# A change to a kernel

A Trainium2 kernel in raw Bass. Each change is traced through the code before it is run; then its result is given, and at the end why.

## The inputs

From the reference program:

~~~python
D_MODEL = 2048
BATCH = 1
SEQ = 256
DEPTH = 2
N_HEADS = 32
HEAD_DIM = 64
SWA_KV_HEADS = 4
SWA_WINDOW = 128
Q_BLOCK = 128
NSA_KV_HEADS = 4
CMP_LEN = 32
CMP_STRIDE = 16
CMP_HIDDEN = 512
SEL_LEN = 64
SEL_TOPK = 16
NSA_WINDOW = 512
D_FF = 5632
CONV_WIDTH = 3
RMS_EPS = 1e-6
MASK_VALUE = -1e30
FORCE_VALUE = 1e30
N_MIXERS = 2
N_SWA_LAYERS = (DEPTH + 1) // 2
N_NSA_LAYERS = DEPTH // 2
SWA_IN = N_HEADS * HEAD_DIM + 2 * SWA_KV_HEADS * HEAD_DIM
NSA_IN = N_HEADS * HEAD_DIM + 6 * NSA_KV_HEADS * HEAD_DIM + 3 * N_HEADS
F32 = jnp.float32
kernel_name = 'hybrid_swa_sink_nsa_convffn'
_drawn_inputs = setup_inputs
def setup_inputs(seed: int = 0) -> dict:
    key = jax.random.key(seed)
    ks = iter(jax.random.split(key, 32))
    def rnd(shape, scale):
        return jax.random.normal(next(ks), shape, jnp.float32) * scale
    HD = N_HEADS * HEAD_DIM
    return {
        'x': rnd((BATCH, SEQ, D_MODEL), 1.0),
        'norm_g': 1.0 + rnd((DEPTH, 4, D_MODEL), 0.02),
        'swa_w_in': rnd((N_SWA_LAYERS, D_MODEL, SWA_IN), D_MODEL ** -0.5),
        'swa_b_in': rnd((N_SWA_LAYERS, SWA_IN), 0.02),
        'swa_sinks': rnd((N_SWA_LAYERS, N_HEADS), 0.5),
        'swa_w_o': rnd((N_SWA_LAYERS, HD, D_MODEL), HD ** -0.5),
        'swa_b_o': rnd((N_SWA_LAYERS, D_MODEL), 0.02),
        'nsa_w_in': rnd((N_NSA_LAYERS, D_MODEL, NSA_IN), D_MODEL ** -0.5),
        'nsa_cmp_pe': rnd((N_NSA_LAYERS, 2, CMP_LEN, HEAD_DIM), 0.1),
        'nsa_cmp_w1': rnd((N_NSA_LAYERS, 2, CMP_LEN * HEAD_DIM, CMP_HIDDEN), (CMP_LEN * HEAD_DIM) ** -0.5),
        'nsa_cmp_b1': rnd((N_NSA_LAYERS, 2, CMP_HIDDEN), 0.02),
        'nsa_cmp_w2': rnd((N_NSA_LAYERS, 2, CMP_HIDDEN, HEAD_DIM), CMP_HIDDEN ** -0.5),
        'nsa_cmp_b2': rnd((N_NSA_LAYERS, 2, HEAD_DIM), 0.02),
        'nsa_w_o': rnd((N_NSA_LAYERS, HD, D_MODEL), HD ** -0.5),
        'ffn_w_gate': rnd((DEPTH, D_MODEL, D_FF), D_MODEL ** -0.5),
        'ffn_w_up': rnd((DEPTH, D_MODEL, D_FF), D_MODEL ** -0.5),
        'ffn_conv_w': rnd((DEPTH, CONV_WIDTH, D_FF), CONV_WIDTH ** -0.5),
        'ffn_conv_b': rnd((DEPTH, D_FF), 0.02),
        'ffn_w_down': rnd((DEPTH, D_FF, D_MODEL), D_FF ** -0.5),
    }
def setup_inputs(seed=0):
    import zlib
    import numpy as np
    out = dict(_drawn_inputs(seed))
    spreads = {}
    factors = {'nsa_cmp_b1': 6.862, 'nsa_cmp_b2': 4.131, 'ffn_conv_b': 3.557}
    for name, (base, spread) in spreads.items():
        noise = np.random.default_rng([zlib.crc32(name.encode()), seed]).standard_normal(out[name].shape)
        drawn = base * np.exp(spread * noise) if base else spread * noise
        out[name] = jnp.asarray(drawn.astype(out[name].dtype))
    for name, factor in factors.items():
        out[name] = (out[name] * factor).astype(out[name].dtype)
    return out
~~~

## The kernel

This version passes the check below. Parts that the changes do not touch are left out, as marked.

~~~python
from contextlib import ExitStack
import numpy as np
import concourse.bass as bass
from concourse import mybir
F32 = mybir.dt.float32
F32R = mybir.dt.float32r
ALU = mybir.AluOpType
ACT = mybir.ActivationFunctionType
P = 128
S = 256
D = 2048
F = 5632
HD = 64
NH = 32
GROUPS = 4
HPG = NH // GROUPS
KT = D // P
FT = F // P
UNIT = 512
UT = UNIT // P
NF = F // UNIT
CK = 2
CW = CK * UNIT
RING = 4
CH = KT // CK
CHF = FT // CK
WINDOW = 128
CMP_LEN, CMP_STRIDE = 32, 16
NC = (S - CMP_LEN) // CMP_STRIDE + 1
EPS = 1e-6
FAR = 1e30
# ... lines 32 to 37 stand in the diff
LAG = 3
def first_chunk(u):
    longer = min(max(u - DN0, 0), 4) + min(max(u - DN1, 0), 4)
    return CH * u + (CHF - CH) * longer
CHUNKS = first_chunk(UNITS)
# ... lines 43 to 49 stand in the diff
    at = [[] for _ in range(CH * UT)]
    for s in range(steps):
        at[lo + s * (hi - lo) // (steps - 1)].append(s)
    return at
def build_program(nc, x, gains, stream, b_in, b_o, sinks, conv, pe, b1, w2, b2k, b2v, w_gates, out):
    with ExitStack() as ctx:
        def sb(name, shape, dt=F32, c=ctx):
            return c.enter_context(nc.sbuf_tensor(name, [P] + shape if isinstance(shape, list) else shape, dt))
        def sem(name):
            return ctx.enter_context(nc.semaphore(name))
        sets = [ctx.enter_context(nc.psum_tensor(f"set{i}", [P, UT, 512], F32)) for i in range(2)]
        ps_scores = [sets[1][:, 0, :], sets[1][:, 1, :]]
        ps_turned = sets[1][:, 2, :]
        ps_o = sets[1][:, 3, :]
# ... lines 64 to 71 left out
        ident = sb("ident", [P])
# ... lines 73 to 82 left out
        b2k_sb = sb("b2k_sb", [1])
# ... lines 84 to 103 left out
        with ExitStack() as c:
# ... lines 105 to 111 left out
            with ExitStack() as c2:
                qg = sb("qg", [UT, S], F32, c2)
            with ExitStack() as c2:
                block_f = sb("block_f", [KT, GROUPS * NC], F32, c2)
            sb("hold_q", [UT * S], F32, c)
            k_raw = sb("k_raw", [2, 2, S], F32, c)
            v_raw = sb("v_raw", [2, 2, S], F32, c)
            k_dup = sb("k_dup", [2, GROUPS, S], F32, c)
            v_nat = sb("v_nat", [2, TT, S], F32, c)
            k_g = sb("k_g", [2, S], F32, c)
# ... lines 122 to 136 stand in the diff
                turned = sb("turned", [2, CAUSAL], F32, c2)
            with ExitStack() as c2:
                wg_raw = sb("wg_raw", [KT, 96], F32, c2)
            sb("hold_s", [(4 + LAG) * CAUSAL], F32, c)
            neg_max = sb("neg_max", [2, TT], F32, c)
            sums = sb("sums", [2, TT], F32, c)
            sink_e = sb("sink_e", [2, TT], F32, c)
            total = sb("total", [2, TT], F32, c)
# ... lines 145 to 153 stand in the diff
        const_in, late_in, filled = sem("const_in"), sem("late_in"), sem("filled")
        x_in = [sem(f"x_in{q}") for q in range(4)]
        prepared = sem("prepared")
        x_ready, sq_ready, sq_used, mean_ready = sem("x_ready"), sem("sq_ready"), sem("sq_used"), sem("mean_ready")
        root_ready, rnorm_ready = sem("root_ready"), sem("rnorm_ready")
        hf_ready, h_hi_ready, h_ready = sem("hf_ready"), sem("h_hi_ready"), sem("h_ready")
        y_sq_ready, sq_sum_ready, y_scaled = sem("y_sq_ready"), sem("sq_sum_ready"), sem("y_scaled")
        k_dup_ready, v_turned, v_ready = sem("k_dup_ready"), sem("v_turned"), sem("v_ready")
        staged, bias_ready = sem("staged"), sem("bias_ready")
        scores_ready, scores_read, exp_ready = sem("scores_ready"), sem("scores_read"), sem("exp_ready")
        total_ready, recip_ready, probs_ready = sem("total_ready"), sem("recip_ready"), sem("probs_ready")
        probs_turned, turned_copied = sem("probs_turned"), sem("turned_copied")
        o_ready, o_hi_ready, o_read = sem("o_ready"), sem("o_hi_ready"), sem("o_read")
        cw_ready, conv_step, gate_ready = sem("cw_ready"), sem("conv_step"), sem("gate_ready")
        hid_f, hid_hi, hid_ready = sem("hid_f"), sem("hid_hi"), sem("hid_ready")
        block_built, block_hi, block_ready = sem("block_built"), sem("block_hi"), sem("block_ready")
        cmp_h_ready, cleared = sem("cmp_h_ready"), sem("cleared")
# ... lines 171 to 176 stand in the diff
        N_CONST = 11
        def items_before(layer, g=0):
# ... lines 179 to 185 stand in the diff
        def set_of(u):
            if u in (KV0, KC1, KW1, WV1):
                return 1
            if Q0 <= u <= O0 or Q1 <= u <= O1 or u in (KS1, WK1):
                return 0
            base = next(b for b in (DN1, FF1, O1, DN0, FF0, O0) if u >= b)
            return (u - base) % 2
# ... lines 193 to 214 left out
        def _(pool):
            nc.gpsimd.memset(ones[:], 1.0).then_inc(filled, 1)
            nc.gpsimd.memset(eps[:], EPS).then_inc(filled, 1)
            nc.gpsimd.memset(ident[:], 0.0).then_inc(filled, 1)
            pool.wait_ge(filled, 3)
            nc.gpsimd.affine_select(out=ident[:], in_=ident[:], compare_op=ALU.not_equal, fill=1.0, base=0,
                                    pattern=[[-1, P]], channel_multiplier=1).then_inc(filled, 1)
            pool_sem = [0]
            made = sem("made")
            def step(ins):
                pool_sem[0] += 1
                ins.then_inc(made, 1)
                pool.wait_ge(made, pool_sem[0])
            def causal(t, window):
                step(nc.gpsimd.affine_select(out=t[:, 0:P], in_=t[:, 0:P], compare_op=ALU.is_ge, fill=FAR,
                                             base=0, pattern=[[-1, P]], channel_multiplier=1))
                last = nc.gpsimd.affine_select(out=t[:, P:], in_=t[:, P:], compare_op=ALU.is_ge, fill=FAR,
                                               base=P, pattern=[[-1, S]], channel_multiplier=1)
                if window:
                    step(last)
                    last = nc.gpsimd.affine_select(out=t[:, P:], in_=t[:, P:], compare_op=ALU.is_ge, fill=FAR,
                                                   base=WINDOW - 1 - P, pattern=[[1, S]], channel_multiplier=-1)
                return last
            def bias_tables(layer):
                step(nc.gpsimd.iota(dist[:, 0:P], pattern=[[-1, P]], base=0, channel_multiplier=1,
                                    allow_small_or_imprecise_dtypes=True))
                step(nc.gpsimd.iota(dist[:, P:], pattern=[[-1, S]], base=P, channel_multiplier=1,
                                    allow_small_or_imprecise_dtypes=True))
                for i in range(HPG):
                    slope = float(np.exp2(np.float32(-8.0 * (i + 1) / NH)))
# ... lines 245 to 260 stand in the diff
                cp(k_g[:, 0, :], k_dup[:, 0, g, :]).then_inc(staged, 1)
                cp(v_g[:, 0, :, :], v_nat[:, 0, :, bass.ds(g * HD, HD)]).then_inc(staged, 1)
                if layer == 0:
                    cp(sinks_g[:], sinks_sb[:, bass.ds(g * HPG, HPG)]).then_inc(staged, 1)
                    cp(neg_sinks_g[:], neg_sinks[:, bass.ds(g * HPG, HPG)]).then_inc(staged, 1)
# ... lines 266 to 274 stand in the diff
                bias_tables(layer)
                pool.wait_ge(k_dup_ready, 1 if layer == 0 else 3)
                pool.wait_ge(v_ready, 1 if layer == 0 else 3)
                if layer == 0:
# ... lines 279 to 286 stand in the diff
                    for n, (i, kind) in enumerate(items):
                        if kind == "sel":
# ... lines 289 to 295 stand in the diff
                pool.wait_ge(chunk_used, first_chunk(ff))
                nc.gpsimd.tensor_copy(cw[:].rearrange("p a b -> p (a b)"), conv_sb[:, layer, 0, :]).then_inc(cw_ready, 1)
                with pool.Fori(1, NF) as f:
                    pool.wait_ge(conv_step, f * 3 + layer * 3 * NF)
# ... lines 300 to 302 left out
        def _(pe):
            mm = nc.tensor.matmul
            def chunk(c, last_c, g, slot, u, rhs, width, kt0, at, tile_before=None):
                w = width
                for t in range(UT):
# ... lines 308 to 314 left out
                    for j in range(CK):
                        cols = slice(j * UNIT + t * P, j * UNIT + (t + 1) * P)
                        first, final = c == 0 and j == 0, c == last_c and j == CK - 1
# ... lines 318 to 357 left out
            def attention(layer, u_q, g, last):
                items = attention_items(layer)
                ib = items_before(layer) + g * len(items)
                pairs = 16 * layer + 4 * g
                at = attention_slots(layer, last)
                def scores(s):
                    i, kind = items[s]
                    hp = slice((i % 2) * HD, (i % 2) * HD + HD)
                    if s == 0:
                        pe.wait_ge(evacuated, u_q)
                        pe.wait_ge(staged, staged_after(layer, g))
                    if s >= 2:
                        pe.wait_ge(scores_read, ib + (s - 1))
# ... lines 371 to 378 stand in the diff
                        ins = mm(b[:, P:CAUSAL], q[:, P:S], k, start=True, stop=True)
                    ins.then_inc(scores_ready, 1)
                def turn(s):
                    kind = items[s][1]
                    pe.wait_ge(probs_ready, ib + (s + 1))
                    if s >= 1:
                        pe.wait_ge(turned_copied, ib + s)
# ... lines 386 to 393 stand in the diff
                    ins.then_inc(probs_turned, 1)
# ... lines 395 to 411 stand in the diff
                        if LAG <= s < len(items) + LAG:
                            turn(s - LAG)
                        if s < len(items):
                            scores(s)
                        if LAG + 1 <= s < len(items) + LAG + 1:
                            outputs(s - LAG - 1)
                return before
            def turn_values(which, b):
                for tt in range(TT):
                    for f in range(2):
                        ins = nc.tensor.transpose(sets[1][:, b, tt * S + f * P:tt * S + (f + 1) * P],
                                                  v_raw[:, which, f, tt * P:(tt + 1) * P], ident[:])
# ... lines 424 to 429 stand in the diff
                        pe.wait_ge(evacuated, UT * (KV0 + 1))
                        turn_values(0, 0)
                        return
                    pe.wait_ge(evacuated, UT * (WV1 + 1))
# ... lines 434 to 461 left out
            for layer in range(2):
# ... lines 463 to 469 left out
                else:
# ... lines 471 to 473 left out
                    unit(KW1, hs)
                    for n, u in enumerate((WK1, WV1)):
                        pe.wait_ge(block_ready, n + 1)
                        unit(u, blocks[n][:].rearrange("p k a b -> p k (a b)"), width=GROUPS * NC)
# ... lines 478 to 484 stand in the diff
                    unit(q0 + 1, hs, lp=(g, CH, UT), tile_before=attention(layer, g * UT + UT * (q0 + 1), g, False))
                def o_waits(c):
                    if c >= 6:
                        pe.wait_ge(o_read, 1 + 16 * layer + CK * c + 2)
                    elif c == 0:
                        pe.wait_ge(o_read, 1 + 16 * layer + 12)
                g = GROUPS - 1
# ... lines 492 to 515 left out
        def _(act):
            A = nc.scalar.activation
# ... lines 518 to 521 left out
            for h in range(2):
                half_p = slice(h * HD, (h + 1) * HD)
                act.dma_start(pe_sb[half_p], pe).then_inc(const_in, 16)
                act.dma_start(b2k_sb[half_p, :], b2k).then_inc(const_in, 16)
            act.dma_start(b2v_sb[0:1, :], b2v).then_inc(const_in, 16)
            def split(g0, more=0, turn=0):
# ... lines 528 to 531 left out
                A(whi[:, slot, :], raw[:, slot, :], ACT.Copy).then_inc(hi_ready, 1)
            def loop_terms(lp):
                return (lp[0] * lp[1], lp[0] * (lp[1] // RING * 16), lp[0] * lp[2]) if lp else (0, 0, 0)
            def unit_first_half(u, lp=None, bias_of=None, scale=1.0, width=S):
# ... lines 536 to 539 left out
                if bias_of is None:
                    if scale == 1.0:
                        A(half[:, st, :, 0:width], sets[st][:, :, 0:width], ACT.Copy).then_inc(half_ready, UT)
                    else:
                        for t in range(UT):
                            A(half[:, st, t, :], sets[st][:, t, 0:S], ACT.Copy, scale=scale).then_inc(half_ready, 1)
                else:
                    for t in range(UT):
                        A(half[:, st, t, :], sets[st][:, t, 0:S], ACT.Identity, bias=bias_of(t),
                          scale=scale).then_inc(half_ready, 1)
# ... lines 550 to 559 left out
            def finish_norm(mean, k):
                A(spare[:], eps[:], ACT.Sqrt)
                act.wait_ge(mean_ready, k + 1)
                A(root[:], mean, ACT.Sqrt, bias=eps[:], scale=1.0 / D).then_inc(root_ready, 1)
            def x_squares(n, q):
                if q >= 2:
                    act.wait_ge(sq_used, 3 * n + q - 1)
                A(sq_sum[:] if q % 2 else squares[:], xT[:, q * 4:(q + 1) * 4, :], ACT.Square).then_inc(sq_ready, 1)
            def first_norm():
# ... lines 569 to 573 left out
                for q in range(4):
                    act.wait_ge(hf_ready, q + 1)
                    A(hs[:, q * 4:(q + 1) * 4, 0:S], half[:, q % 2], ACT.Copy).then_inc(h_hi_ready, 1)
# ... lines 577 to 587 left out
            def y_evac(u, base, k, lp=None, bias_of=None):
                def evac():
# ... lines 590 to 594 left out
                    if base + k >= 1:
                        act.wait_ge(sq_sum_ready, i * per + (base + k))
                    A(squares[:], y[:, bass.ds(i * (per * UT) + k * UT, UT), :], ACT.Square).then_inc(y_sq_ready, 1)
                return evac
            def attention(layer, g, last):
                items = attention_items(layer)
                ib = items_before(layer) + g * len(items)
                pairs = 16 * layer + 4 * g
                at = attention_slots(layer, last)
                def copy_turned(s):
                    act.wait_ge(probs_turned, ib + (s + 1))
# ... lines 606 to 619 stand in the diff
                                scale=-1.0, accum_out=sums[:, b, t:t + 1])
                    if kind == "swa":
                        ins = A(sink_e[:, b, :], neg_max[:, b, :], ACT.Exp, bias=sinks_g[:, i:i + 1])
                    ins.then_inc(exp_ready, 1)
                def pair_high(s):
                    p = items[s][0] // 2
                    act.wait_ge(o_ready, ib + (s + 1))
                    A(os_[:, bass.ds(g * 4 + p, 1), 0:S].rearrange("p a b -> p (a b)"), ps_o[:, 0:S],
                      ACT.Copy).then_inc(o_hi_ready, 1)
                def step(tile):
                    for s in at[tile]:
                        if s == 0:
                            act.wait_ge(staged, staged_after(layer, g))
# ... lines 633 to 639 stand in the diff
                return step
            def attention_unit(u, evac, step, lp=None):
                more, turn, _ = loop_terms(lp)
                g0 = first_chunk(u)
                for tile in range(CH * UT):
                    step(tile)
# ... lines 646 to 652 left out
            for layer in range(2):
# ... lines 654 to 657 left out
                else:
                    prenorm(2, 4, KC1)
                    def kc_evac():
                        finish_norm(ps_mean_x[2], 4)
                        act.dma_start(wg_raw[:], w_gates).then_inc(late_in, 16)
                        act.dma_start(w2k_sb[:, :, 0:HD], w2[:, 0]).then_inc(late_in, 16)
                        act.dma_start(w2k_sb[:, :, HD:P], w2[:, 0]).then_inc(late_in, 16)
                        act.dma_start(w2v_sb[:], w2[:, 1]).then_inc(late_in, 16)
                        unit_first_half(KC1)
                    unit(KC1, kc_evac, done=CH)
                    for n, u in enumerate((KS1, KW1)):
                        unit(u, lambda u=u: unit_first_half(u))
                        act.wait_ge(block_built, n + 1)
                        A(blocks[n][:, :, 0, :], block_f[:], ACT.Copy).then_inc(block_hi, 1)
                        if n == 0:
                            act.wait_ge(late_in, 64)
                            A(wg_split[:, :, 0, :], wg_raw[:], ACT.Copy).then_inc(wg_hi, 1)
                    for n, u in enumerate((WK1, WV1)):
                        def evac(u=u, n=n):
                            unit_first_half(u, width=GROUPS * NC)
                            act.wait_ge(evacuated, UT * (u + 1))
                            A(cmp_h[:, n], cmp_z[:], ACT.Gelu_apprx_tanh).then_inc(cmp_h_ready, 1)
                        unit(u, evac)
                def after_values():
                    if layer == 0:
                        act.wait_ge(v_turned, 1)
                        A(v_nat[:, 0].rearrange("p a b -> p (a b)"), sets[1][:, 0, :], ACT.Copy).then_inc(v_ready, 1)
                        return
                    for w in range(2):
                        act.wait_ge(v_turned, 2 + w)
                        A(v_nat[:, w].rearrange("p a b -> p (a b)"), sets[1][:, w, :], ACT.Copy).then_inc(v_ready, 1)
                    act.wait_ge(kc_done, 1)
                    A(kc_all[:], ps_turned[:, 0:GROUPS * NC], ACT.Identity, bias=b2k_sb[:]).then_inc(kc_ready, 1)
                    act.wait_ge(gate_dot, 1)
                    A(vc_all[0:NC, :], ps_o[0:NC, 0:S], ACT.Copy).then_inc(vc_ready, 1)
                    act.wait_ge(neg_r_ready, 1)
                    for tt in range(TT):
                        ins = A(gates[:, tt, :], ps_o[:, S + tt * 96:S + (tt + 1) * 96], ACT.Exp,
                                scale=neg_r[:, tt:tt + 1])
                    ins.then_inc(gate_exp, 1)
                def q_evac(u, lp=None):
                    if layer == 1:
                        return lambda: unit_first_half(u, lp)
                    if lp is None:
                        return lambda: unit_first_half(u, lp, scale=-HD ** -0.5, bias_of=lambda t: b_q[:, t:t + 1])
                    return lambda: unit_first_half(
                        u, lp, scale=-HD ** -0.5, bias_of=lambda t: b_q[:, bass.ds(lp[0] * UT + (UT + t), 1)])
                if layer == 0:
                    act.wait_ge(prepared, 1)
# ... lines 707 to 712 stand in the diff
                    attention_unit(q0 + 1, q_evac(q0 + 1, lp), attention(layer, g, False), lp)
                bias_of = (lambda k: lambda t: b_o_sb[:, k * UT + t:k * UT + t + 1]) if layer == 0 else lambda k: None
                base = 8 * layer
                attention_unit(o0, y_evac(o0, base, 0, None, bias_of(0)), attention(layer, GROUPS - 1, True))
                for k in range(1, 4):
                    unit(o0 + k, y_evac(o0 + k, base, k, None, bias_of(k)))
                finish_norm(ps_mean, 4 * layer + 1)
                prenorm(2 * layer + 1, 4 * layer + 2, ff)
                def ffn_pair(ff, lp, f, first=False):
# ... lines 722 to 731 left out
                    A(gate[:], gate[:], ACT.Silu).then_inc(gate_ready, 1)
# ... lines 733 to 737 left out
                    A(hid[:, bass.ds(f * UT, UT), 0:S], gate[:], ACT.Copy).then_inc(hid_hi, 1)
# ... lines 739 to 751 left out
        def _(dve):
            V = nc.vector
            dve.wait_ge(const_in, 16 * N_CONST)
            V.tensor_scalar(b_q[:], b_in_sb[:, 0:16], -HD ** -0.5, None, ALU.mult).then_inc(o_read, 1)
            V.tensor_scalar(neg_sinks[:], sinks_sb[:], -1.0, None, ALU.mult).then_inc(prepared, 1)
            def split(g0, more=0):
                slot = g0 % RING
                dve.wait_ge(hi_ready, more + (g0 + 1))
                V.tensor_tensor(wlo[:, slot, :], raw[:, slot, :], whi[:, slot, :].bitcast(F32),
                                ALU.subtract).then_inc(lo_ready, 1)
# ... lines 762 to 773 left out
            def add_halves(u, dst, lp=None, scale=None, width=S):
                _, more_e = loop_terms(lp)
                st = set_of(u)
                for t in range(UT):
                    dve.wait_ge(half_ready, more_e + (UT * u + t + 1))
                    b, h = sets[st][:, t, width:2 * width], half[:, st, t, 0:width]
                    if scale is None:
                        ins = V.tensor_tensor(dst(t), h, b, ALU.add)
                    else:
                        ins = V.scalar_tensor_tensor(dst(t), b, scale, h, ALU.mult, ALU.add)
# ... lines 784 to 788 left out
            def first_norm():
                n, gain = 0, 0
                finish_norm(0)
                def scaled(q):
                    for t in range(UT):
                        ins = V.scalar_tensor_tensor(half[:, q % 2, t, :], xT[:, q * 4 + t, :],
                                                     g_sb[:, gain, q * 4 + t:q * 4 + t + 1], rnorm[:], ALU.mult, ALU.mult)
                    ins.then_inc(hf_ready, 1)
                def low(q):
                    dve.wait_ge(h_hi_ready, 4 * n + q + 1)
                    V.tensor_tensor(hs[:, q * 4:(q + 1) * 4, S:2 * S], half[:, q % 2],
                                    hs[:, q * 4:(q + 1) * 4, 0:S].bitcast(F32), ALU.subtract).then_inc(h_ready, 1)
# ... lines 801 to 809 left out
            def low_of_h(n, gain, q):
                dve.wait_ge(h_hi_ready, 4 * n + q + 1)
                for t in range(UT):
                    kt = q * 4 + t
                    ins = V.scalar_tensor_tensor(hs[:, kt, S:2 * S], xT[:, kt, :], g_sb[:, gain, kt:kt + 1],
                                                 hs[:, kt, 0:S].bitcast(F32), ALU.mult, ALU.subtract)
                ins.then_inc(h_ready, 1)
            def norms(n, gain, u=None):
                finish_norm(2 * n + 1)
                dve.wait_ge(y_scaled, 8 * n + 4)
                for q in range(4):
                    part = y[:, q * 4:(q + 1) * 4, :]
                    V.tensor_tensor(part, part, row_of_r(UT), ALU.mult).then_inc(y_scaled, 1)
                    dve.wait_ge(y_scaled, 8 * n + 4 + q + 1)
                    V.tensor_tensor(xT[:, q * 4:(q + 1) * 4, :], xT[:, q * 4:(q + 1) * 4, :], y[:, q * 4:(q + 1) * 4, :],
                                    ALU.add).then_inc(x_ready if u is not None else out_ready, 1)
# ... lines 826 to 834 left out
            def times_r(u, t, k):
                dve.wait_ge(evacuated, UT * (u + 1))
                V.tensor_tensor(t, t, row_of_r(t.shape[1]), ALU.mult).then_inc(summed, 1)
                dve.wait_ge(summed, k)
            def y_evac(u, base, k, gain, lp=None):
                def evac():
                    i, per = (lp[0], 2) if lp else (0, 0)
                    add_halves(u, lambda t: y[:, bass.ds(i * (per * UT) + (k * UT + t), 1), :].rearrange("p a b -> p (a b)"), lp)
                    dve.wait_ge(y_sq_ready, i * per + (base + k + 1))
                    if lp is None and k == 0:
                        V.tensor_copy(sq_sum[:], squares[:]).then_inc(sq_sum_ready, 1)
                    else:
                        dve.wait_ge(sq_sum_ready, i * per + (base + k))
                        V.tensor_tensor(sq_sum[:], sq_sum[:], squares[:], ALU.add).then_inc(sq_sum_ready, 1)
# ... lines 849 to 854 left out
            def attention(layer, g, last):
                items = attention_items(layer)
                ib = items_before(layer) + g * len(items)
                at = attention_slots(layer, last)
                tb = 8 * GROUPS * layer + g * HPG
                def add_bias(s):
                    i, kind = items[s]
                    b = s % 2
                    dve.wait_ge(scores_ready, ib + (s + 1))
# ... lines 864 to 872 stand in the diff
                            out=scored[:, b, cols], in0=ps_scores[b][:, cols], in1=table[:, i, cols], scale=1.0,
                            scalar=neg_sinks_g[:, i:i + 1] if kind == "swa" else NO_KEY,
                            op0=ALU.add, op1=ALU.min, accum_out=neg_max[:, b, t:t + 1])
                    ins.then_inc(scores_read, 1)
                def normalize(s):
# ... lines 878 to 895 stand in the diff
                        if kind == "swa":
                            ins = V.tensor_scalar(e, e, r, None, ALU.mult)
                        else:
                            c = 3 * i + which[kind]
                            ins = V.tensor_scalar(e, e, r, gates_g[:, t, c:c + 1], ALU.mult, ALU.mult)
                    ins.then_inc(probs_ready, 1)
                def pair_low(s):
                    p = items[s][0] // 2
                    dve.wait_ge(o_hi_ready, 16 * layer + 4 * g + (p + 1))
                    at_pair = os_[:, bass.ds(g * 4 + p, 1), :].rearrange("p a b -> p (a b)")
                    V.tensor_tensor(at_pair[:, S:2 * S], ps_o[:, 0:S], at_pair[:, 0:S].bitcast(F32),
                                    ALU.subtract).then_inc(o_read, 1)
# ... lines 908 to 914 stand in the diff
                        if 1 <= s < len(items) + 1:
                            normalize(s - 1)
                return step
            def attention_unit(u, evac, step, lp=None):
                more, _ = loop_terms(lp)
                g0 = first_chunk(u)
                for tile in range(CH * UT):
# ... lines 922 to 932 left out
            def build_blocks(n):
                for j in range(GROUPS):
                    hp = (j % 2) * HD
                    for par in range(2):
# ... lines 937 to 939 left out
                        ins = V.tensor_tensor(block_f[par * HD:(par + 1) * HD, :, j * NC:(j + 1) * NC], kv, emb, ALU.add)
# ... lines 941 to 943 left out
            for layer in range(2):
# ... lines 945 to 952 left out
                else:
# ... lines 954 to 959 left out
                    for n, u in enumerate((KS1, KW1)):
# ... lines 961 to 965 left out
                        V.tensor_tensor(blocks[n][:, :, 1, :], block_f[:], blocks[n][:, :, 0, :].bitcast(F32),
                                        ALU.subtract).then_inc(block_ready, 1)
                        if n == 0:
# ... lines 969 to 971 left out
                            V.tensor_tensor(wg_split[:, :, 1, :], wg_raw[:], wg_split[:, :, 0, :].bitcast(F32),
                                            ALU.subtract).then_inc(wg_ready, 1)
                    for n, u in enumerate((WK1, WV1)):
                        w = GROUPS * NC
                        def evac():
                            for t in range(UT):
# ... lines 978 to 981 left out
                                V.scalar_tensor_tensor(cmp_z[:, t, :], sets[st][:, t, w:2 * w], b1_sb[:, n, t:t + 1],
                                                       half[:, st, t, 0:w], ALU.add, ALU.add).then_inc(evacuated, 1)
# ... lines 984 to 986 left out
                def q_evac(u, lp):
# ... lines 988 to 993 left out
                    for t in range(UT):
                        ins = V.tensor_tensor(half[:, st, t, :], half[:, st, t, :], sets[st][:, t, S:2 * S], ALU.add)
# ... lines 996 to 1016 left out
                base = 8 * layer
# ... lines 1018 to 1022 left out
                def ffn_pair(ff, lp, f, first=False):
# ... lines 1024 to 1042 left out
                    for w in (1, 0):
                        split(g0 + RING + 1 - w, more)
                        dve.wait_ge(conv_step, steps + (2 - w))
                        for t in range(UT):
                            ins = V.scalar_tensor_tensor(gate[:, t, :], gate_in[:, t, w:w + S], cw[:, t, w:w + 1],
# ... lines 1048 to 1091 left out
    for layer in range(2):
# ... lines 1093 to 1127 left out
~~~

## The check

Each version is built for the chip and then run in the instruction-level simulator with its race detector on. The run must end, and the outputs must be finite and agree with the reference within bounds. A version can fail by a data race, a semaphore race, a deadlock, NaN or inf, wrong values, a read of memory that it has not written, or a refusal by the build. The simulator fills memory that was never written with NaN and refuses most reads of bytes that still belong to an earlier tile. The race detector takes semaphore waits and drains, with what follows from them, as order. Queue order serves between TensorE's matmuls and transposes, except in the row-tile case below; on another engine it does not order a compute instruction's write after an earlier compute instruction's read, whatever the distance. It also counts as data races, when nothing orders them, two engines on one PSUM bank and 32-partition quadrant, reads included; two matmuls from different row tiles of one tiling mode into one bank and quadrant; and two Pool instructions in which different Q7 cores both read or both write the same 16 partitions, the cores being counted from each operand's start partition. A wait on an engine's compute instruction covers its earlier compute instructions. Most reads of SBUF or PSUM bytes last written under another tensor's name are refused, padding included.

## Change 1, to the kernel above

~~~diff
--- before.py
+++ after.py
@@ -32,6 +32,7 @@
 NO_KEY = 1e20
 CAUSAL = S // 2 * 3
 TT = S // P
+NP = 16
 KV0, Q0, O0, FF0, DN0 = 0, 1, 5, 9, 31
 KC1, KS1, KW1, WK1, WV1, Q1, O1, FF1, DN1 = 35, 36, 37, 38, 39, 40, 44, 48, 70
 UNITS = 74
@@ -43,7 +44,7 @@
 def attention_items(layer):
     if layer == 0:
         return [(i, "swa") for i in range(HPG)]
-    return [(i, k) for i in range(HPG) for k in ("sel", "win", "cmp")]
+    return [(0, "cmp")] + [(i, k) for i in range(HPG) for k in ("sel", "win")]
 def attention_slots(layer, last):
     steps = len(attention_items(layer)) + LAG + 2
     lo, hi = (0, 23) if last else (1, 30)
@@ -122,15 +123,17 @@
             v_g = sb("v_g", [2, TT, HD], F32, c)
             kc_all = sb("kc_all", [GROUPS * NC], F32, c)
             vc_all = sb("vc_all", [GROUPS * HD], F32, c)
-            kc_g = sb("kc_g", [NC], F32, c)
-            vc_g = sb("vc_g", [HD], F32, c)
+            kc_g = sb("kc_g", [2, NP], F32, c)
+            repeat = sb("repeat", [HPG * NP], F32, c)
+            vc_rep = sb("vc_rep", [GROUPS * HD], F32, c)
+            own_head = sb("own_head", [HPG], F32, c)
             gates = sb("gates", [TT, 96], F32, c)
             gates_g = sb("gates_g", [TT, 24], F32, c)
             sinks_g = sb("sinks_g", [HPG], F32, c)
             neg_sinks_g = sb("neg_sinks_g", [HPG], F32, c)
             dist = sb("dist", [CAUSAL], F32, c)
             bias = sb("bias", [HPG, CAUSAL], F32, c)
-            bias_c = sb("bias_c", [HPG, 2 * NC], F32, c)
+            bias_c = sb("bias_c", [TT, HPG, NP], F32, c)
             with ExitStack() as c2:
                 scored = sb("scored", [2, CAUSAL], F32, c2)
                 probs = sb("probs", [LAG, CAUSAL], F32, c2)
@@ -145,9 +148,16 @@
             recip = sb("recip", [2, TT], F32, c)
             neg_r = sb("neg_r", [TT], F32, c)
             cmp_z = sb("cmp_z", [UT, GROUPS * NC], F32, c)
-            cmp_h = sb("cmp_h", [2, UT, GROUPS * NC], F32, c)
-            w2k_sb = sb("w2k_sb", [UT, P], F32, c)
-            w2v_sb = sb("w2v_sb", [UT, HD], F32, c)
+            low_c = sb("low_c", [TT, HPG], F32, c)
+            sum_c = sb("sum_c", [TT, HPG], F32, c)
+            with ExitStack() as c2:
+                cmp_h = sb("cmp_h", [2, UT, GROUPS * NC], F32, c2)
+                w2k_sb = sb("w2k_sb", [UT, P], F32, c2)
+                w2v_sb = sb("w2v_sb", [UT, HD], F32, c2)
+            with ExitStack() as c2:
+                vc_g = sb("vc_g", [UT, 2, HD], F32, c2)
+                probs_c = sb("probs_c", [TT, HPG, NP], F32, c2)
+                turned_c = sb("turned_c", [S], F32, c2)
         raw_in = [sem(f"raw_in{i}") for i in range(RING)]
         hi_ready, lo_ready, chunk_used = sem("hi_ready"), sem("lo_ready"), sem("chunk_used")
         half_ready, evacuated = sem("half_ready"), sem("evacuated")
@@ -171,6 +181,8 @@
         wg_hi, wg_ready, kc_done, gate_dot, kc_ready = sem("wg_hi"), sem("wg_ready"), sem("kc_done"), sem("gate_dot"), sem("kc_ready")
         vc_ready, gate_exp, gate_plus, gates_ready = sem("vc_ready"), sem("gate_exp"), sem("gate_plus"), sem("gates_ready")
         rnorm_turned, neg_r_ready, q_summed = sem("rnorm_turned"), sem("neg_r_ready"), sem("q_summed")
+        vc_rep_done = sem("vc_rep_done")
+        cmp_made, vc_rep_ready, vc_staged, cmp_step = sem("cmp_made"), sem("vc_rep_ready"), sem("vc_staged"), sem("cmp_step")
         summed, ffn_scaled = sem("summed"), sem("ffn_scaled")
         passed_dve, passed_pool = sem("passed_dve"), sem("passed_pool")
         out_ready, out_done = sem("out_ready"), sem("out_done")
@@ -179,7 +191,7 @@
             return (0 if layer == 0 else GROUPS * HPG) + g * len(attention_items(layer))
         def bias_before(layer):
             return 0 if layer == 0 else HPG + 3 * HPG
-        n_bias = [HPG, 2 * HPG]
+        n_bias = [HPG, HPG + 1]
         n_staged = [4, 7]
         def staged_after(layer, g):
             return (0 if layer == 0 else GROUPS * n_staged[0]) + n_staged[layer] * (g + 1)
@@ -245,16 +257,25 @@
                     step(nc.gpsimd.tensor_scalar(bias[:, i, :], dist[:], slope, 1.0, ALU.mult, ALU.mult))
                     causal(bias[:, i, :], layer == 0).then_inc(bias_ready, 1)
                 if layer == 1:
-                    step(nc.gpsimd.iota(dist[:, 0:2 * NC].rearrange("p (t n) -> p t n", t=TT),
-                                        pattern=[[P, TT], [-CMP_STRIDE, NC]], base=1 - CMP_LEN, channel_multiplier=1,
+                    step(nc.gpsimd.iota(dist[:, 0:2 * NP].rearrange("p (t n) -> p t n", t=TT),
+                                        pattern=[[P, TT], [-CMP_STRIDE, NP]], base=1 - CMP_LEN, channel_multiplier=1,
                                         allow_small_or_imprecise_dtypes=True))
                     for i in range(HPG):
                         slope = float(np.exp2(np.float32(-8.0 * (i + 1) / NH)))
-                        step(nc.gpsimd.tensor_scalar(bias_c[:, i, :], dist[:, 0:2 * NC], slope, 1.0, ALU.mult, ALU.mult))
-                        t = bias_c[:, i, :].rearrange("p (t n) -> p t n", t=TT)
-                        nc.gpsimd.affine_select(out=t, in_=t, compare_op=ALU.is_ge, fill=FAR, base=1 - CMP_LEN,
-                                                pattern=[[P, TT], [-CMP_STRIDE, NC]],
-                                                channel_multiplier=1).then_inc(bias_ready, 1)
+                        step(nc.gpsimd.tensor_scalar(bias_c[:, :, i, :], dist[:, 0:2 * NP].rearrange("p (t n) -> p t n", t=TT),
+                                                     slope, 1.0, ALU.mult, ALU.mult))
+                    nc.gpsimd.affine_select(out=bias_c[:], in_=bias_c[:], compare_op=ALU.is_ge, fill=FAR, base=1 - CMP_LEN,
+                                            pattern=[[P, TT], [0, HPG], [-CMP_STRIDE, NP]],
+                                            channel_multiplier=1).then_inc(bias_ready, 1)
+                    step(nc.gpsimd.memset(kc_g[:], 0.0))
+                    step(nc.gpsimd.tensor_copy(repeat[0:NC].rearrange("p (h n) -> p h n", h=HPG),
+                                               ident[0:NC, 0:NP].unsqueeze(1).to_broadcast([NC, HPG, NP])))
+                    step(nc.gpsimd.memset(own_head[:], 1.0))
+                    step(nc.gpsimd.affine_select(out=own_head[:], in_=own_head[:], compare_op=ALU.is_ge, fill=0.0, base=0,
+                                                 pattern=[[-NP, HPG]], channel_multiplier=1))
+                    nc.gpsimd.affine_select(out=own_head[:], in_=own_head[:], compare_op=ALU.is_ge, fill=0.0,
+                                            base=NP - 1, pattern=[[NP, HPG]], channel_multiplier=-1).then_inc(cmp_made, 1)
+                    pool.wait_ge(cmp_made, 1)
             def stage(layer, g):
                 pool.wait_ge(o_ready, items_before(layer, g))
                 cp = nc.gpsimd.tensor_copy
@@ -266,9 +287,14 @@
                     return
                 cp(k_g[:, 1, :], k_dup[:, 1, g, :]).then_inc(staged, 1)
                 cp(v_g[:, 1, :, :], v_nat[:, 1, :, bass.ds(g * HD, HD)]).then_inc(staged, 1)
-                cp(kc_g[:], kc_all[:, bass.ds(g * NC, NC)]).then_inc(staged, 1)
-                cp(vc_g[0:NC, :], vc_all[0:NC, bass.ds(g * HD, HD)]).then_inc(staged, 1)
+                for par in range(2):
+                    hp = slice(par * HD, (par + 1) * HD)
+                    cp(kc_g[hp, par, 0:NC], kc_all[hp, bass.ds(g * NC, NC)]).then_inc(staged, 1)
                 cp(gates_g[:], gates[:, :, bass.ds(g * 24, 24)]).then_inc(staged, 1)
+                nc.gpsimd.tensor_tensor(vc_g[:].rearrange("p a b d -> p (a b) d"),
+                                        vc_rep[:, bass.ds(g * HD, HD)].unsqueeze(1).to_broadcast([P, HPG, HD]),
+                                        own_head[:].unsqueeze(2).to_broadcast([P, HPG, HD]),
+                                        ALU.mult).then_inc(vc_staged, 1)
             for layer in range(2):
                 if layer == 1:
                     pool.wait_ge(chunk_used, first_chunk(KC1))
@@ -279,8 +305,8 @@
                     pool.wait_ge(prepared, 1)
                 else:
                     pool.wait_ge(kc_ready, 1)
-                    pool.wait_ge(vc_ready, 1)
                     pool.wait_ge(gates_ready, 1)
+                    pool.wait_ge(vc_rep_ready, 1)
                 stage(layer, 0)
                 items = attention_items(layer)
                 with pool.Fori(0, GROUPS - 1) as g:
@@ -289,7 +315,7 @@
                             continue
                         pool.wait_ge(scores_read, g * len(items) + (items_before(layer) + n + 1))
                         pool.sem_inc(passed_pool, 1)
-                        t = bias_c[:, i, :] if kind == "cmp" else bias[:, i, :]
+                        t = bias_c[:].rearrange("p a b n -> p (a b n)") if kind == "cmp" else bias[:, i, :]
                         nc.gpsimd.tensor_scalar(t, t, 0.25, 1.0, ALU.mult, ALU.mult).then_inc(bias_ready, 1)
                     stage(layer, g + 1)
                 ff = FF0 if layer == 0 else FF1
@@ -371,8 +397,10 @@
                     q = qg[hp, i // 2, :]
                     b = ps_scores[s % 2]
                     if kind == "cmp":
-                        mm(b[:, 0:NC], q[:, 0:P], kc_g[hp, :], start=True, stop=True)
-                        ins = mm(b[:, NC:2 * NC], q[:, P:S], kc_g[hp, :], start=True, stop=True)
+                        for t in range(TT):
+                            for p in range(HPG // 2):
+                                ins = mm(b[:, t * P + p * 2 * NP:t * P + (p + 1) * 2 * NP], qg[:, p, t * P:(t + 1) * P],
+                                         kc_g[:].rearrange("p a n -> p (a n)"), start=True, stop=True)
                     else:
                         k = k_g[hp, 1 if kind == "win" else 0, :]
                         mm(b[:, 0:P], q[:, 0:P], k[:, 0:P], start=True, stop=True)
@@ -386,8 +414,8 @@
                     e = probs[:, s % LAG, :]
                     if kind == "cmp":
                         for t in range(TT):
-                            ins = nc.tensor.transpose(ps_turned[0:NC, t * P:(t + 1) * P], e[:, t * NC:(t + 1) * NC],
-                                                      ident[:])
+                            ins = nc.tensor.transpose(ps_turned[:, t * P:(t + 1) * P],
+                                                      probs_c[:, t].rearrange("p a n -> p (a n)"), ident[:])
                     else:
                         for t in range(3):
                             ins = nc.tensor.transpose(ps_turned[:, t * P:(t + 1) * P], e[:, t * P:(t + 1) * P], ident[:])
@@ -395,17 +423,20 @@
                 def outputs(s):
                     i, kind = items[s]
                     hp = slice((i % 2) * HD, (i % 2) * HD + HD)
-                    first = kind in ("swa", "sel")
                     pe.wait_ge(turned_copied, ib + (s + 1))
-                    if first and i % 2 == 0:
+                    starts = kind == "cmp" or kind == "sel" and i % 2 == 0 and i > 0
+                    if kind == "cmp":
+                        pe.wait_ge(vc_staged, g + 1)
+                    if starts or kind == "swa" and i % 2 == 0:
                         pe.wait_ge(o_read, 1 + pairs + i // 2)
+                    if starts:
+                        ins = mm(ps_o[:, 0:S], vc_g[:, i // 2].rearrange("p b d -> p (b d)"), turned_c[:],
+                                 start=True, stop=False)
                     e = turned[:, s % 2, :]
-                    if kind == "cmp":
-                        ins = mm(ps_o[hp, 0:S], vc_g[0:NC, :], e[0:NC, 0:S], start=False, stop=True)
-                    else:
+                    if kind != "cmp":
                         v = v_g[:, 1 if kind == "win" else 0]
-                        mm(ps_o[hp, 0:S], v[:, 0, :], e[:, 0:S], start=first, stop=False)
-                        ins = mm(ps_o[hp, P:S], v[:, 1, :], e[:, S:CAUSAL], start=False, stop=kind == "swa")
+                        mm(ps_o[hp, 0:S], v[:, 0, :], e[:, 0:S], start=kind == "swa", stop=False)
+                        ins = mm(ps_o[hp, P:S], v[:, 1, :], e[:, S:CAUSAL], start=False, stop=kind != "sel")
                     ins.then_inc(o_ready, 1)
                 def before(tile):
                     for s in at[tile]:
@@ -424,6 +455,12 @@
                 ins.then_inc(v_turned, 1)
             def after_q0(layer):
                 def after(c):
+                    if layer == 1 and c == CH - 1:
+                        pe.wait_ge(vc_ready, 1)
+                        pe.wait_ge(cmp_made, 1)
+                        pe.wait_ge(v_ready, 3)
+                        mm(sets[1][:, 0, 0:GROUPS * HD], repeat[0:NC, :], vc_all[0:NC, :],
+                           start=True, stop=True).then_inc(vc_rep_done, 1)
                     if c != 5:
                         return
                     if layer == 0:
@@ -478,7 +515,7 @@
                 unit(q0, hs, after_chunk=after_q0(layer))
                 if layer == 1:
                     pe.wait_ge(kc_ready, 1)
-                    pe.wait_ge(vc_ready, 1)
+                    pe.wait_ge(vc_rep_ready, 1)
                     pe.wait_ge(gate_exp, 1)
                 pe.wait_ge(v_ready, 1 if layer == 0 else 3)
                 with pe.Fori(0, GROUPS - 1) as g:
@@ -606,14 +643,19 @@
                     if s >= 2:
                         act.wait_ge(o_ready, ib + (s - 1))
                     if items[s][1] == "cmp":
-                        A(turned[0:NC, s % 2, 0:S], ps_turned[0:NC, 0:S], ACT.Copy).then_inc(turned_copied, 1)
+                        act.wait_ge(o_ready, ib)
+                        A(turned_c[:], ps_turned[:, 0:S], ACT.Copy).then_inc(turned_copied, 1)
                     else:
                         A(turned[:, s % 2, :], ps_turned[:, 0:CAUSAL], ACT.Copy).then_inc(turned_copied, 1)
                 def exponents(s):
                     i, kind = items[s]
+                    if kind == "cmp":
+                        act.wait_ge(cmp_step, g * 6 + 3)
+                        A(probs_c[:], probs_c[:], ACT.Exp, scale=-1.0).then_inc(exp_ready, 1)
+                        return
                     act.wait_ge(scores_read, ib + (s + 1))
                     b = s % 2
-                    ends = (0, NC, 2 * NC) if kind == "cmp" else (0, P, CAUSAL)
+                    ends = (0, P, CAUSAL)
                     for t in range(TT):
                         cols = slice(ends[t], ends[t + 1])
                         ins = A(probs[:, s % LAG, cols], scored[:, b, cols], ACT.Exp, bias=neg_max[:, b, t:t + 1],
@@ -633,7 +675,7 @@
                         if LAG <= s < len(items) + LAG:
                             copy_turned(s - LAG)
                         o = s - LAG - 2
-                        if o >= 0 and items[o][0] % 2 == 1 and items[o][1] in ("swa", "cmp"):
+                        if o >= 0 and items[o][0] % 2 == 1 and items[o][1] in ("swa", "win"):
                             pair_high(o)
                         if s < len(items):
                             exponents(s)
@@ -707,6 +749,9 @@
                 def q0_evac():
                     after_values()
                     q_evac(q0)()
+                    if layer == 1:
+                        act.wait_ge(vc_rep_done, 1)
+                        A(vc_rep[:], sets[1][:, 0, 0:GROUPS * HD], ACT.Copy).then_inc(vc_rep_ready, 1)
                 unit(q0, q0_evac)
                 with act.Fori(0, GROUPS - 1) as g:
                     lp = (g, CH, UT)
@@ -864,9 +909,22 @@
                     if s == 0:
                         dve.wait_ge(bias_ready, bias_before(layer) + n_bias[layer] * (g + 1))
                         dve.wait_ge(staged, staged_after(layer, g))
+                    if kind == "cmp":
+                        dve.wait_ge(probs_turned, ib)
+                        flat = probs_c[:].rearrange("p a b n -> p (a b n)")
+                        V.tensor_tensor(flat, ps_scores[b][:, 0:TT * HPG * NP], bias_c[:].rearrange("p a b n -> p (a b n)"),
+                                        ALU.add).then_inc(scores_read, 1)
+                        dve.wait_ge(scores_read, ib + (s + 1))
+                        V.tensor_reduce(low_c[:], probs_c[:], mybir.AxisListType.X, ALU.min).then_inc(cmp_step, 1)
+                        dve.wait_ge(cmp_step, g * 6 + 1)
+                        V.tensor_scalar(low_c[:], low_c[:], NO_KEY, None, ALU.min).then_inc(cmp_step, 1)
+                        dve.wait_ge(cmp_step, g * 6 + 2)
+                        V.tensor_tensor(probs_c[:], probs_c[:], low_c[:].unsqueeze(3).to_broadcast([P, TT, HPG, NP]),
+                                        ALU.subtract).then_inc(cmp_step, 1)
+                        return
                     dve.sem_inc(passed_dve, 1)
-                    ends = (0, NC, 2 * NC) if kind == "cmp" else (0, P, CAUSAL)
-                    table = bias_c if kind == "cmp" else bias
+                    ends = (0, P, CAUSAL)
+                    table = bias
                     for t in range(TT):
                         cols = slice(ends[t], ends[t + 1])
                         ins = V.tensor_tensor_reduce(
@@ -878,18 +936,28 @@
                     i, kind = items[s]
                     b = s % 2
                     dve.wait_ge(exp_ready, ib + (s + 1))
+                    if kind == "cmp":
+                        V.tensor_reduce(sum_c[:], probs_c[:], mybir.AxisListType.X, ALU.add).then_inc(cmp_step, 1)
+                        dve.wait_ge(cmp_step, g * 6 + 4)
+                        V.tensor_scalar(sum_c[:], sum_c[:], 1e-30, None, ALU.max).then_inc(cmp_step, 1)
+                        dve.wait_ge(cmp_step, g * 6 + 5)
+                        V.reciprocal(sum_c[:], sum_c[:]).then_inc(recip_ready, 1)
+                        dve.wait_ge(recip_ready, ib + (s + 1))
+                        gates_c = gates_g[:].rearrange("p t (h k) -> p t h k", k=3)[:, :, :, 0]
+                        V.tensor_tensor(sum_c[:], sum_c[:], gates_c, ALU.mult).then_inc(cmp_step, 1)
+                        dve.wait_ge(cmp_step, g * 6 + 6)
+                        V.tensor_tensor(probs_c[:], probs_c[:], sum_c[:].unsqueeze(3).to_broadcast([P, TT, HPG, NP]),
+                                        ALU.mult).then_inc(probs_ready, 1)
+                        return
                     tot = sums
                     if kind == "swa":
                         V.tensor_tensor(total[:, b, :], sums[:, b, :], sink_e[:, b, :], ALU.add).then_inc(total_ready, 1)
-                    elif kind == "cmp":
-                        V.tensor_scalar(total[:, b, :], sums[:, b, :], 1e-30, None, ALU.max).then_inc(total_ready, 1)
-                    if kind in ("swa", "cmp"):
                         tot = total
                         dve.wait_ge(total_ready, tb + (i + 1))
                     V.reciprocal(recip[:, b, :], tot[:, b, :]).then_inc(recip_ready, 1)
                     dve.wait_ge(recip_ready, ib + (s + 1))
-                    ends = (0, NC, 2 * NC) if kind == "cmp" else (0, P, CAUSAL)
-                    which = {"cmp": 0, "sel": 1, "win": 2}
+                    ends = (0, P, CAUSAL)
+                    which = {"sel": 1, "win": 2}
                     for t in range(TT):
                         e = probs[:, s % LAG, ends[t]:ends[t + 1]]
                         r = recip[:, b, t:t + 1]
@@ -908,7 +976,7 @@
                 def step(tile):
                     for s in at[tile]:
                         o = s - LAG - 2
-                        if o >= 0 and items[o][0] % 2 == 1 and items[o][1] in ("swa", "cmp"):
+                        if o >= 0 and items[o][0] % 2 == 1 and items[o][1] in ("swa", "win"):
                             pair_low(o)
                         if s < len(items):
                             add_bias(s)
~~~

### Trace

1. Hunks in order.
- `NP = 16`; layer-1 items become one `cmp` plus 16 `sel`/`win`, 17 per group.
- New or reshaped SBUF: `kc_g [2,16]`, `repeat`, `vc_rep`, `own_head`, `bias_c [2,8,16]`, `low_c`, `sum_c`. Scope one holds `cmp_h`, `w2k_sb`, `w2v_sb`; scope two `vc_g`, `probs_c`, `turned_c` over the same bytes.
- New semaphores `vc_rep_done`, `cmp_made`, `vc_rep_ready`, `vc_staged`, `cmp_step`; `n_bias[1] = 9`.
- Pool: tables, `kc_g` memset, `repeat`, `own_head`; `stage` builds `vc_g`; waits `vc_rep_ready`.
- PE: eight `cmp` score matmuls, full transposes, `outputs` opened by a `vc_g` matmul, a `repeat` matmul into `sets[1]` bank 0.
- ACT: `turned_c` copy, `cmp` Exp, `pair_high` on `win`, `vc_rep` copy.
- DVE: `cmp` branches of `add_bias`, `normalize`; `pair_low` on `win`.

2. Do the counts agree? `bias_before(1) = HPG + 3 * HPG = 32`. Layer 1 tables give 8 + 1 = 9. The Pool loop skips `sel` and scales at `cmp` and eight `win`: 9 per group. DVE waits 32 + 9(g+1) = 41, 50, 59, 68. `staged` in layer 1: two `k_g`, two `v_g`, two `kc_g`, one `gates_g` = 7, matching `n_staged`. `cmp_step` rises three times in `add_bias` and three in `normalize`: 6 per group, waits g*6+1 to g*6+6. Every item increments `o_ready` once; for `cmp` `ins` is the `vc_g` matmul. Steps fall from 29 to 22 over slots 1..30 or 0..23. All counts balance.

3. Do the two aliased scopes overflow their space or lack a holder? Scope one: 480 + 512 + 256 = 1248 floats, 4992 bytes. Scope two: 512 + 256 + 256 = 1024 floats. No `hold_` tensor follows, but line 153 is the last allocation before the semaphores, and lines 84 to 111 lie earlier. Net growth is about 400 floats; the total cannot be formed.

4. Are the aliased bytes handed over in order? `vc_g` overlies `cmp_h` and the start of `w2k_sb`. Pool writes it after `vc_rep_ready`, which follows `vc_rep_done`, a PE matmul at `c == CH - 1`, later on PE than the `c == 5` work that reads `cmp_h` and `w2*`. A wait on that instruction covers the earlier ones. `probs_c` and `turned_c` are first written after `staged`, which follows the same chain. `vc_g[:]`, `flat` and `turned_c[:]` are whole writes before any read under the new names.

5. The `repeat` matmul writes `sets[1]` bank 0 while Q1 uses set 0. ACT read banks 0 and 1 for `v_nat`; `pe.wait_ge(v_ready, 3)` closes that. `repeat[0:NC]` and `vc_all[0:NC]` are written before `cmp_made` and `vc_ready`. ACT then reads bank 0 for `vc_rep`; the next write, `scores(0)`, follows `pe.wait_ge(vc_rep_ready, 1)`. ACT raises `vc_ready` and `v_ready` in `after_values` without needing the last chunk, as far as the printed lines show.

6. Values of the `cmp` path. Column h*16+n of `repeat` is `ident[r,n]`, so `vc_rep` row h*16+n holds `vc_all[n]`, and n = 15 gives zero. `own_head`: p − 16h ≥ 0 and 15 + 16h − p ≥ 0. `kc_g` is block-diagonal by parity, so columns t*128 + p*32 + par*16 + n belong to head 2p+par, matching `bias_c [t,h,n]`. For n = 15 the test is t*128 + p − 240 − 31 ≤ −16, filled with `FAR`; after three scalings by 0.25 it is still above `NO_KEY`. A fully masked row gets exp of about −1e28 = 0, sum 1e-30, and 0 × 1e30 = 0. The values hold.

7. PSUM accumulation in `ps_o`. The `vc_g` matmul covers 128 partitions, columns 0:256, `start=True`. The Trainium skill, PSUM — Partial Sum Buffer, states that the flag clears the bank's bits on the written quadrants and the write sets them on its columns. Later `start=False` matmuls add. It opens pair 0 at s = 0 and pairs 1 to 3 at `sel` of heads 2, 4, 6, each behind `o_read >= 1 + pairs + i // 2`. Pair 0 ends at s = 4; `pair_low(4)` runs at step 9; `outputs(5)` runs at step 9 and waits for it. No cycle arises.

8. `probs_c` across engines. ACT Exp waits `cmp_step` g*6+3; `normalize` waits `exp_ready`; `turn(0)` waits `probs_ready`; the next group's add waits `probs_turned >= ib`. `turned_c` is last read at `outputs(13)`; `act.wait_ge(o_ready, ib)` precedes the rewrite. `vc_g` is rewritten after `pool.wait_ge(o_ready, items_before(layer, g))`. The Pool scaling of `bias_c` waits `scores_read`, raised by the add itself. These are ordered.

9. Does removing `passed_dve` or the ACT `scores_read` wait for `cmp` open anything? The `cmp` Exp touches neither `scored` nor `neg_max`. No wait on `passed_dve` is printed. Bank 0 reuse at `scores(2)` waits `scores_read >= ib + 1`, the `cmp` add.

10. `scored` and `neg_max` slots with 17 items. `add_bias(s)` writes slot s % 2, last read by `exponents(s-2)`. The cover is `normalize(s-2)`, in the previous step, which waits `exp_ready >= ib + s − 1`. `normalize(0)` keeps its wait. Across groups, `normalize(16)` precedes the next group. `probs` slot s % 3 was read by `turn(s-3)`; ACT runs `copy_turned(s-3)` first, which waits `probs_turned`. For `turned`, `copy_turned(1)` has no `o_ready` wait of its own, but `copy_turned(0)` waited `o_ready >= ib`. This closes.

11. DVE same-engine pairs. `normalize(1)` writes `recip` slot 1, last read by `normalize(15)` of the previous group; the `exp_ready` chain through `staged`, `o_ready` and `probs_ready` covers it. `recip` slot b between s−2 and s: `normalize(s)` waits `exp_ready`, and later self-waits on `recip_ready` of s−1 cover the reads of s−2. `sum_c` and `low_c` rewrites come a group later, behind `probs_turned`. In `add_bias` the subtract follows waits on both earlier steps.

12. Pool neighbours. The new iota writes `dist` after stepped reads. The `bias_c` select is unstepped, and the later stepped memset covers it. The `kc_g` memset is waited before the copies. The check counts two Pool instructions in which different Q7 cores both read or both write the same 16 partitions, cores counted from the start partition. The copy for par = 1 starts at partition 64, so cores 0 to 3 handle partitions 64 to 127 of `kc_g` and `kc_all`. Other accesses of `kc_g` there: the memset, by cores 4 to 7, ordered by `step`; and the same copy of the previous group, by the same cores. `kc_all[64:128]` has no other Pool reader; par = 0 covers partitions 0 to 63. The neighbouring unwaited copies touch those partitions through cores 4 to 7, but on other tensors, so no common bytes exist. The Trainium skill does not say whether such a pair counts without shared bytes.

13. Operand legality. Pool touches no PSUM. `probs_c` patterns have three free dimensions. DVE's add has one PSUM input. The `ps_o` writes of `outputs` change from K=128, M=128 to M=64; all of these use full rows, so no row-tile pair arises among them. `scores(0)` uses K=128 into bank 0, later K=64 writes follow waits.

14. No certain fault was found. The riskiest new accesses are the partition-64 Pool copy into `kc_g`, closed by `step(nc.gpsimd.memset(kc_g[:], 0.0))` and the `o_ready` wait, and the aliased `vc_g` write, closed by `pool.wait_ge(vc_rep_ready, 1)`. A data race from the partition-64 copy is the leading residual risk. The forecast is a pass.

Verdict before the run: it passes the check (chance of passing: 66 in 100).

### Result

The version failed with a data race.

~~~text
RaceCondition: Serialization hazard (Pool instruction with Q7 core 4 reading SBUF partitions 64-79 then Pool instruction with Q7 core 0 reading SBUF partitions 64-79): the earlier instruction is Pool instruction #139 and engine Pool is only synchronized with Pool instructions through #135 when the current instruction issues; two Q7 cores both reading, or both writing, the same 16 SBUF partitions at the same time can corrupt data and hang the Pool engine (seen on trn2 hardware). Make the Pool engine wait for the earlier instruction's completion before it issues the current one.
Earlier instruction:
I-449 :  PL TensorCopy out=[dt.float32@v_g_set+128:[[256, 128], [1, 128]]] in=[dt.float32@v_nat_set+512:[[1024, 128], [256, 2], [1, 64]]]  update:S[staged]++1
Current instruction:
I-451 :  PL TensorCopy out=[dt.float32@kc_g_set+2064:[[32, 64], [1, 15]]] in=[dt.float32@kc_all_set+3840:[[60, 64], [1, 15]]]  update:S[staged]++1
~~~

## Trying a fix

The message sets Pool #139, the `v_g` copy from `v_nat[:, 1]`, against the current copy of `kc_all` into `kc_g`. The first starts at partition 0, so core 4 reads partitions 64-79. The second is the `par = 1` turn of `cp(kc_g[hp, par, 0:NC], ...)`; it starts at partition 64, so core 0 reads them. Both reading the same 16 partitions is enough: step 12 saw these core numbers but wrongly asked for common bytes. Pool is synchronized only through #135, and `stage` has no wait between its copies. The change split the full `kc_g` copy by parity. A repair that keeps the offset copy in its place must finish the four `k_g` and `v_g` copies first, and finish the offset copy before `gates_g` and `vc_g`, which have the same slip. Only Pool raises `staged`: 16 + 7g before a layer-1 stage, so the waits are 16 + 7g + 4 and + 6. The `par = 0` copy touches partitions 0-63 only and needs no wait.

~~~diff
--- before.py
+++ after.py
@@ -288,7 +288,9 @@
                 cp(k_g[:, 1, :], k_dup[:, 1, g, :]).then_inc(staged, 1)
                 cp(v_g[:, 1, :, :], v_nat[:, 1, :, bass.ds(g * HD, HD)]).then_inc(staged, 1)
+                pool.wait_ge(staged, n_staged[layer] * g + (GROUPS * n_staged[0] + 4))
                 for par in range(2):
                     hp = slice(par * HD, (par + 1) * HD)
                     cp(kc_g[hp, par, 0:NC], kc_all[hp, bass.ds(g * NC, NC)]).then_inc(staged, 1)
+                pool.wait_ge(staged, n_staged[layer] * g + (GROUPS * n_staged[0] + 6))
                 cp(gates_g[:], gates[:, :, bass.ds(g * 24, 24)]).then_inc(staged, 1)
                 nc.gpsimd.tensor_tensor(vc_g[:].rearrange("p a b d -> p (a b) d"),
~~~

The first wait covers every full-partition Pool instruction before the offset copy, and the second covers that copy before the next ones. Both wait only on increments Pool has already issued, so no deadlock arises, and later increments are ordered after the waits. No total changes. The loop value is a product plus a constant, like other waits here. What remains is a second fault in the new `cmp` path or left-out lines, hidden by this early stop. Chance of passing: 80 in 100.

The patched version passed the check.

The pass confirms that the two waits on `staged` are enough for this check; neither was tried alone, and the patched version was not run on a chip. The patch cures the fault and keeps the parity layout. It gives up the overlap of the offset copy with the full-partition copies and with the `vc_g` multiply. Another place to mend is `kc_g` itself, built by one full-partition multiply with a parity mask.

## Why change 1 failed

The deciding rule comes from the check: Pool cores are counted from each operand's start partition, and order between Pool instructions comes from a wait or a drain, not from the queue. Before the change every copy in `stage` started at partition 0, so each core stayed on its own partitions, and as no copy wrote bytes that another read or wrote, no wait was needed between them.

The message reports corruption and hangs on trn2. This kernel was not run on a chip.

The trace in hindsight. Step 12 reached the pair and dismissed it: "on other tensors, so no common bytes exist". The check's wording, restated in the same step, speaks only of "the same 16 partitions". With cores 0 to 3 against cores 4 to 7 already derived, and no `pool.wait_ge` between the layer-1 `cp` lines of `stage`, the race was certain in `stage(1, 0)`.

Step 14 is false in calling the copy closed by `step(nc.gpsimd.memset(kc_g[:], 0.0))` and the `o_ready` wait. Both come before all the copies of `stage` and order none of them against another; the patched version needed waits inside `stage`. The counts of steps 2, 3, 6, 7 and 8 recount correctly. Step 3 misnames one line: in the old file the last allocation is line 150, `w2v_sb`, and line 153 already declares semaphores; nothing turned on it. The trace named no second fault, and the passing run shows none.

To carry over. When a change adds a Pool instruction whose operand starts at a partition other than 0, count its Q7 cores from that start and compare them with those of every unordered Pool instruction over the same partitions, whatever tensors they touch. Where different cores both read or both write the same 16 partitions, the check needs a wait or a drain between the two instructions, or start partitions that give those 16 partitions to the same core in both.
